# A change to a kernel

A Trainium2 kernel in Tile. Each change is traced through the code before it is run; then its result is given, and at the end why.

## The inputs

From the reference program:

~~~python
D_MODEL = 1024
BATCH = 1
SEQ = 512
DEPTH = 1
DEC_BATCH = 1
DEC_SEQ = 64
PAST_LEN = 512
CHUNK = 64
HEAD_DIM = 64
A_HEADS = 8
B_HEADS = 8
IDX_HEADS = 4
IDX_DIM = 64
TOPK_MAX = 256
ROPE_THETA = 500000.0
ROT_DIM = HEAD_DIM // 4
Q_BLOCK = 128
N_GROUPS = 4
EXPERTS_PER_GROUP = 8
N_EXPERTS = N_GROUPS * EXPERTS_PER_GROUP
TOP_K_EXPERTS = 2
D_EXPERT = 256
N_BRANCHES = 2
RMS_EPS = 1e-6
A_WIDTH = A_HEADS * HEAD_DIM
B_WIDTH = B_HEADS * HEAD_DIM
IN_WIDTH = 3 * A_WIDTH + IDX_HEADS * IDX_DIM + IDX_DIM + IDX_HEADS + 3 * B_WIDTH + N_BRANCHES * D_MODEL
kernel_name = 'hybrid_dsa_stickbreak_hmoe_stream_step'
_drawn_inputs = setup_inputs
def setup_inputs(seed: int = 0) -> dict:
    key = jax.random.key(seed)
    ks = jax.random.split(key, 26)
    def nrm(k, shape, scale=1.0):
        return jax.random.normal(k, shape, jnp.float32) * scale
    return {
        'x_prompt': nrm(ks[0], (BATCH, SEQ, D_MODEL)),
        'x_sample': nrm(ks[1], (DEC_BATCH, DEC_SEQ, D_MODEL)),
        'cache_a_k': nrm(ks[2], (DEPTH, DEC_BATCH, PAST_LEN, A_HEADS, HEAD_DIM)),
        'cache_a_v': nrm(ks[3], (DEPTH, DEC_BATCH, PAST_LEN, A_HEADS, HEAD_DIM)),
        'cache_a_kidx': nrm(ks[4], (DEPTH, DEC_BATCH, PAST_LEN, IDX_DIM)),
        'cache_b_k': nrm(ks[5], (DEPTH, DEC_BATCH, PAST_LEN, B_HEADS, HEAD_DIM)),
        'cache_b_v': nrm(ks[6], (DEPTH, DEC_BATCH, PAST_LEN, B_HEADS, HEAD_DIM)),
        'c_prompt': nrm(ks[7], (BATCH, D_MODEL)),
        'c_sample': nrm(ks[8], (DEC_BATCH, D_MODEL)),
        'w_ada': nrm(ks[9], (DEPTH, D_MODEL, 6 * D_MODEL), 0.5 * D_MODEL ** -0.5),
        'b_ada': nrm(ks[10], (DEPTH, 6 * D_MODEL), 0.02),
        'norm1_g': 1.0 + nrm(ks[11], (DEPTH, D_MODEL), 0.02),
        'w_in': nrm(ks[12], (DEPTH, D_MODEL, IN_WIDTH), D_MODEL ** -0.5),
        'qnorm_g': 1.0 + nrm(ks[13], (DEPTH, HEAD_DIM), 0.02),
        'knorm_g': 1.0 + nrm(ks[14], (DEPTH, HEAD_DIM), 0.02),
        'w_up_a': nrm(ks[15], (DEPTH, A_WIDTH, D_MODEL), A_WIDTH ** -0.5),
        'w_up_b': nrm(ks[16], (DEPTH, B_WIDTH, D_MODEL), B_WIDTH ** -0.5),
        'w_out': nrm(ks[17], (DEPTH, D_MODEL, D_MODEL), D_MODEL ** -0.5),
        'norm2_g': 1.0 + nrm(ks[18], (DEPTH, D_MODEL), 0.02),
        'w_rg': nrm(ks[19], (DEPTH, D_MODEL, N_GROUPS), D_MODEL ** -0.5),
        'b_rg': nrm(ks[20], (DEPTH, N_GROUPS), 0.01),
        'w_re': nrm(ks[21], (DEPTH, D_MODEL, N_EXPERTS), D_MODEL ** -0.5),
        'b_re': nrm(ks[22], (DEPTH, N_EXPERTS), 0.01),
        'w_e_gate': nrm(ks[23], (DEPTH, N_EXPERTS, D_MODEL, D_EXPERT), D_MODEL ** -0.5),
        'w_e_up': nrm(ks[24], (DEPTH, N_EXPERTS, D_MODEL, D_EXPERT), D_MODEL ** -0.5),
        'w_e_down': nrm(ks[25], (DEPTH, N_EXPERTS, D_EXPERT, D_MODEL), D_EXPERT ** -0.5),
    }
def setup_inputs(seed=0):
    import zlib
    import numpy as np
    out = dict(_drawn_inputs(seed))
    spreads = {}
    factors = {'cache_a_k': 2.903,
     'cache_a_kidx': 2.841,
     'cache_b_k': 8.0,
     'cache_b_v': 3.18,
     'norm1_g': 2.896,
     'qnorm_g': 8.0,
     'knorm_g': 2.926,
     'norm2_g': 5.411,
     'b_rg': 8.0,
     'b_re': 8.0}
    for name, (base, spread) in spreads.items():
        noise = np.random.default_rng([zlib.crc32(name.encode()), seed]).standard_normal(out[name].shape)
        drawn = base * np.exp(spread * noise) if base else spread * noise
        out[name] = jnp.asarray(drawn.astype(out[name].dtype))
    for name, factor in factors.items():
        out[name] = (out[name] * factor).astype(out[name].dtype)
    return out
~~~

## The kernel

This version passes the check below. Parts that the changes do not touch are left out, as marked.

~~~python
from contextlib import ExitStack
import numpy as np
import concourse.bass as bass
import concourse.tile as tile
from concourse import mybir
from concourse._compat import with_exitstack
F32 = mybir.dt.float32
F32R = mybir.dt.float32r
BF = mybir.dt.bfloat16
I32 = mybir.dt.int32
AF = mybir.ActivationFunctionType
ALU = mybir.AluOpType
# ... lines 13 to 20 left out
NT = 5
EPS = 1e-6
KD = 8
# ... lines 24 to 40 left out
def body(ctx, tc, I, O):
# ... lines 42 to 49 left out
    ps = ctx.enter_context(tc.tile_pool(name="ps", bufs=1, space=PSUM))
# ... lines 51 to 53 left out
    mm_ps, s_ps, tp_ps, av_ps = bank("mm", 2), bank("s", 3), bank("tp", 2), bank("av", 1)
# ... lines 55 to 81 left out
    w8 = ctx.enter_context(tc.tile_pool(name="w8", bufs=1, side="right"))
    V_cm, Vp = open_pool(name="V", bufs=1, side="right")
    wada = I["w_ada"][0].rearrange("(k p) n -> p k n", p=128)
# ... lines 85 to 94 left out
    hT = hTp.tile([128, KD, 1216], F32R, name="hT")
# ... lines 96 to 99 left out
    def load_x(t):
        r = rows(t)
        xt[t] = xp.tile([128, D], F32, name="x", tag="x", bufs=4)
        sp.dma_start(xt[t][:r], I["x_prompt"][0, t * 128:t * 128 + r] if t < 4 else I["x_sample"][0])
# ... lines 104 to 126 left out
        w = wa0[hf, k] = xp.tile([128, 2, 512], F32, name="wa0", tag="raw", bufs=8)
        sp.dma_start(w, wada[:, k, 0:2048].rearrange("p (v n) -> p v n", v=2)[:, :, hf * 512:(hf + 1) * 512])
    ada = {}
    def ada_part(hf, k):
        if k == 0:
            ada[hf] = av_ps("ada0")
        w, p = wa0[hf, k], ada[hf]
        for j in range(4):
            pe.matmul(p[32 * j:32 * j + 32, 0:256], cl[:, k].rearrange("p g r -> p (g r)"),
                      w[:, j // 2, (j % 2) * 256:(j % 2) * 256 + 256], start=(k == 0), stop=(k == KD - 1))
    def ada_last(hf):
        p = ada[hf]
        m = xp.tile([128, 256], F32, name="m0", tag="m0", bufs=1)
        dve.tensor_copy(m, p[:, 0:256])
        tpm = tp_ps("tpm")
        for b in range(2):
            pe.transpose(tpm[:, b * 128:(b + 1) * 128], m[:, b * 128:(b + 1) * 128], ident)
        for g in range(2):
            dve.tensor_add(mod1[:, g, :, hf * 4:hf * 4 + 4].rearrange("p v (j b) -> p v j b", j=2),
                           tpm[:, 0:256].rearrange("p (b v j r) -> p v j b r", b=2, v=2, j=2)[:, :, :, :, 16 * g],
                           prT[:, 0:16].rearrange("p (v h j b) -> p v h j b", v=2, h=2, j=2)[:, :, hf])
            dve.scalar_tensor_tensor(s1[:, g, hf * 4:hf * 4 + 4], mod1[:, g, 1, hf * 4:hf * 4 + 4], 1.0,
                                     prT[:, 48 + hf * 4:52 + hf * 4], op0=ALU.add, op1=ALU.mult)
    rope = hTp.tile([128, NT, 32], F32, name="rope")
    trib = hTp.tile([128, 192], BF, name="trib")
    trib_f = xp.tile([128, 192], F32, name="trib_f", tag="modrow", bufs=1)
    gq = hTp.tile([128, 2, 64], F32, name="gq")
    def load_weights(src, n, pool_=None, tag="raw", bufs=2):
        raw = (pool_ or w8).tile([128, src.shape[0] // 128, n], F32, name="raw", tag=tag, bufs=bufs)
        sp.dma_start(raw, src.rearrange("(k p) n -> p k n", p=128))
        return raw
    def weight_tiles(n, pool_=None, tags=("whi", "wlo"), bufs=2, kk=KD):
        return [(pool_ or w8).tile([128, kk, n], F32R, name=nm, tag=tag, bufs=bufs)
                for nm, tag in zip(("whi", "wlo"), tags)]
    def split_loaded(raw, hi, lo, a, eng):
        act.copy(hi[:, a:a + 2], raw[:, a:a + 2])
        eng.tensor_tensor(lo[:, a:a + 2], raw[:, a:a + 2], hi[:, a:a + 2].bitcast(F32), op=ALU.subtract)
    def split_weights(src, n, eng=dve):
# ... lines 165 to 171 stand in the diff
            a, b = lhs_hi(k), lhs_lo(k)
            pe.matmul(p[:, :n], a, hi[:, k, :], start=(k == 0), stop=False)
            pe.matmul(p[:, :n], a, lo[:, k, :], start=False, stop=False)
            pe.matmul(p[:, :n], b, hi[:, k, :], start=False, stop=(k == KD - 1))
    hn = {}
    def norm_in(k, eng):
        h = hn[k] = hTp.tile([128, NTOK], F32, name="h", tag="sg", bufs=4)
        for g, a, b in ((0, 0, 512), (1, 512, 576)):
            eng.tensor_scalar(h[:, a:b], xnT[:, k, a:b], s1[:, g, k:k + 1], mod1[:, g, 0, k:k + 1],
                              op0=ALU.mult, op1=ALU.add)
    def norm_hi(k):
        for g, a, b in ((0, 0, 512), (1, 512, 576)):
            act.activation(hT[:, k, a:b], xnT[:, k, a:b], AF.Identity, scale=s1[:, g, k:k + 1],
                           bias=mod1[:, g, 0, k:k + 1])
    def norm_lo(k):
        dve.tensor_sub(hT[:, k, LP:LP + 576], hn[k], hT[:, k, 0:576].bitcast(F32))
        pool.tensor_copy(hT[:, k, LS:LS + 64], hT[:, k, LP + 512:LP + 576].bitcast(F32))
    first_rows = {}
    def index_part(t, hi, lo, ks):
        p = first_rows[t] if t in first_rows else (mm_ps if t in (4, 0) else s_ps)("pj")
        first_rows[t] = p
        if t < 4:
            three(p, 324, lambda k: hT[:, k, HP + t * 128:HP + t * 128 + 128],
                  lambda k: hT[:, k, LP + t * 128:LP + t * 128 + 128], hi, lo, ks)
        else:
            for k in range(*ks):
                pe.matmul(p[:, :324], hT[:, k, HS:HS + 128], hi[:, k, :], start=(k == 0), stop=False)
                pe.matmul(p[:, :324], hT[:, k, HS:HS + 128], lo[:, k, :], start=False, stop=(k == KD - 1))
    with tc.manual_schedule(engines=ENG):
        load_x(0)
        sp.dma_start(ident, I["c_ident"])
        load_x(1)
        sp.dma_start(csil[0:8], I["c_prompt"].rearrange("o (k p) -> (o k) p", p=128))
        sp.dma_start(csil[8:16], I["c_sample"].rearrange("o (k p) -> (o k) p", p=128))
        load_x(2)
        sp.dma_start(prow[0:48], I["b_ada"].rearrange("o (k p) -> (o k) p", p=128))
        sp.dma_start(prow[48:56], I["norm1_g"].rearrange("o (k p) -> (o k) p", p=128))
        sp.dma_start(prow[56:64], I["norm2_g"].rearrange("o (k p) -> (o k) p", p=128))
# ... lines 210 to 215 left out
        hi, lo = wqk = weight_tiles(324, Vp, ("v", "v", "v"), 3)
        raw = load_weights(I["w_in"][0][:, CQI:CQI + 324], 324, Vp, "v", 3)
# ... lines 218 to 248 left out
        sp.dma_start(rope[:, 0:4, :], I["c_rope"][0:512].rearrange("(t p) c -> p t c", p=128))
        sp.dma_start(rope[0:64, 4, :], I["c_rope"][512:576])
        sp.dma_start(gq[:, 0, :], I["qnorm_g"].to_broadcast([128, 64]))
        sp.dma_start(gq[:, 1, :], I["knorm_g"].to_broadcast([128, 64]))
        sp.dma_start(trib_f, I["c_causal"])
# ... lines 254 to 261 left out
        split_loaded(raw, hi, lo, 0, dve)
        norm_hi(2)
        norm_lo(2)
        split_loaded(raw, hi, lo, 2, dve)
        norm_hi(3)
        norm_lo(3)
        split_loaded(raw, hi, lo, 4, pool)
        split_loaded(raw, hi, lo, 6, pool)
        ada_part(1, 0)
        for k in range(4):
            for t in (0, 1, 2, 3, 4):
                index_part(t, hi, lo, (k, k + 1))
                if k == 3 and t == 1:
                    ada_last(1)
                    for kk in (4, 6):
                        norm_in(kk, dve)
                    for kk in (5, 7):
                        norm_in(kk, pool)
                    for kk in range(4, 8):
                        norm_hi(kk)
                        norm_lo(kk)
            for kk in ((1, 2), (3, 4), (5, 6, 7), ())[k]:
                ada_part(1, kk)
        for k in range(4, 7):
            for t in range(5):
                index_part(t, hi, lo, (k, k + 1))
        dve.tensor_scalar(trib, trib_f, -1.0e9, None, op0=ALU.mult)
    x_cm.__exit__(None, None, None)
    w_in = I["w_in"][0]
    fillers = []
    def stacked_sum(p, n):
        u = work.tile([64, 324], F32, name="vsum", tag="vsum")
        act.copy(u[:, :n], p[64:128, :n])
        dve.tensor_add(u[:, :n], p[0:64, :n], u[:, :n])
        return u[:, :n]
    def stacked(p, n, lhs, hi, lo):
        for k in range(KD):
            pe.matmul(p[:, :n], lhs(k), hi[:, k, :], start=(k == 0), stop=False)
            pe.matmul(p[:, :n], lhs(k), lo[:, k, :], start=False, stop=(k == KD - 1))
        return stacked_sum(p, n)
    def steps(g, n=999):
        for _ in range(n):
            if next(g, "end") == "end":
                return
    pending = []
    def advance():
        for g in list(pending):
            if next(g, True):
                pending.remove(g)
    def flush():
        while pending:
            advance()
# ... lines 314 to 320 stand in the diff
        for t in (4, 0, 1, 2, 3):
            p = banks[t % 2]("pj")
            for k in range(KD):
                if t < 4:
                    three(p, 256, lambda k: hT[:, k, HP + t * 128:HP + t * 128 + 128],
                          lambda k: hT[:, k, LP + t * 128:LP + t * 128 + 128], hi, lo, (k, k + 1))
                else:
                    pe.matmul(p[:, :256], hT[:, k, HS:HS + 128], hi[:, k, :], start=(k == 0), stop=False)
                    pe.matmul(p[:, :256], hT[:, k, HS:HS + 128], lo[:, k, :], start=False, stop=(k == KD - 1))
                if k < KD - 1:
                    yield
            pending.append(handler(t, p[:, :256] if t < 4 else stacked_sum(p, 256)))
            advance()
            yield
    def project(c0, n, handler, order=(4, 0, 1, 2, 3), w=None, banks=(mm_ps, mm_ps)):
        hi, lo = w or split_weights(w_in[:, c0:c0 + n], n, pool)
        for _ in range(3):
            if fillers:
                fillers.pop(0)()
        for t in order:
            p = banks[t % 2]("pj")
            if t < 4:
                three(p, n, lambda k: hT[:, k, HP + t * 128:HP + t * 128 + 128],
                      lambda k: hT[:, k, LP + t * 128:LP + t * 128 + 128], hi, lo)
                pending.append(handler(t, p[:, :n]))
            else:
                pending.append(handler(t, stacked(p, n, lambda k: hT[:, k, HS:HS + 128], hi, lo)))
            advance()
    def three_T(p, hi, lo, cs, a, b, ks=(0, KD)):
        for k in range(*ks):
            pe.matmul(p[:, :b - a], hi[:, k, cs], hT[:, k, a:b], start=(k == 0), stop=False)
            pe.matmul(p[:, :b - a], lo[:, k, cs], hT[:, k, a:b], start=False, stop=False)
            pe.matmul(p[:, :b - a], hi[:, k, cs], hT[:, k, LP + a:LP + b], start=False, stop=(k == KD - 1))
    def project_T(w, n, dst, dst_s):
        hi, lo = w
        for _ in range(4):
            if fillers:
                fillers.pop(0)()
        for cc in range(n // 128):
            for a, b in ((0, 256), (256, 576)):
                p = mm_ps("pj")
                three_T(p, hi, lo, slice(cc * 128, cc * 128 + 128), a, b)
# ... lines 363 to 366 left out
                advance()
    def do_rope(dst, src, t, nh, eng=dve):
# ... lines 369 to 372 left out
        eng.tensor_tensor(a[:r, :nh], src[:, :, 0:16], tab[:, :, 0:16].to_broadcast([r, nh, 16]), op=ALU.mult)
        turned_ = src[:, :, 0:16].rearrange("p h (i c) -> p h i c", i=2)[:, :, ::-1]
        eng.tensor_tensor(b[:r, :nh].rearrange("p h (i c) -> p h i c", i=2), turned_,
                          tab[:, :, 16:32].rearrange("p o (i c) -> p o i c", i=2).to_broadcast([r, nh, 2, 8]), op=ALU.mult)
        eng.tensor_tensor(dst[:, :, 0:16], a[:r, :nh], b[:r, :nh], op=ALU.add)
# ... lines 378 to 383 left out
        tp = tp_ps("tpq")
# ... lines 385 to 396 left out
    def normed_handler(c, gi, out, dst_p, dst_s, both=True):
        def f(t, p):
            r = rows(t)
            if t % 2 or not both:
                y = work.tile([128, 4, 64], F32, name="yn", tag="yh", bufs=3)
            else:
                y = Wp.tile([128, 4, 64], F32, name="yn", tag="wb", bufs=3)
            src = p[:r].rearrange("p (h d) -> p h d", h=4)
            sq = Tp.tile([128, 4, 64], F32, name="sqh", tag="sqh", bufs=2)
            act.activation(sq[:r], src, AF.Square)
            dve.tensor_mul(y[:r], src, gq[:r, gi, None, :].to_broadcast([r, 4, 64]))
            ss = small.tile([128, 4], F32, name="ssh", tag="ssh")
            dve.reduce_sum(ss[:r], sq[:r], axis=AX.X)
            rs = rstd_of(ss[:r], 4, 1.0 / 64, "rsh")
            yield
            dve.tensor_mul(y[:r], y[:r], rs[:, :, None].to_broadcast([r, 4, 64]))
            do_rope(y[:r], y[:r], t, 4, pool)
            yf = y.rearrange("p h d -> p (h d)")
            if out:
                sp.dma_start(out_rows(out, t, c * 256, 256), yf[:r])
            yield
            yield
            if t < 4:
                to_T(yf, t, c if gi else None, dst_p[:, 2 * c:2 * c + 2, ..., t * 128:t * 128 + 128])
            else:
                to_T(yf, t, c, dst_s[:, 2 * c:2 * c + 2])
        return f
# ... lines 424 to 447 left out
    def qk_tiles():
        return (Tp.tile([128, 4, 2, SEQ], F32R, name="qT", tag="qT"), Tp.tile([128, 4, DEC], F32, name="qS", tag="qS"),
                Tp.tile([128, 4, SEQ], F32, name="kT", tag="kT"), Tp.tile([128, 4, DEC], F32, name="kN", tag="kN"))
    def cache_load(src):
        raw = w8.tile([128, 4, 512], F32, name="craw", tag="raw", bufs=2)
        sp.dma_start(raw, src.rearrange("o b (c p) h d -> p (o b c) (h d)", p=128))
        return raw
    def cache_pair(raw, pr):
        tp = tp_ps("tpc")
        for c in range(4):
            pe.transpose(tp[:, c * 128:(c + 1) * 128], raw[:, c, pr * 128:(pr + 1) * 128], ident)
        kc = Tp.tile([128, 512], F32, name="kc", tag="kc", bufs=2)
        act.copy(kc, tp)
        return kc
    def key_rounded(hh, kT, c, j):
        a, b = 64 * j, 64 - 64 * j
        dve.tensor_copy(hh[a:a + 64], kT[a:a + 64, c])
        dve.tensor_copy(hh[b:b + 64], hh[a:a + 64].bitcast(F32))
    def key_rest(lo, hh, kT, c):
        for j in range(2):
            a = 64 * j
            dve.tensor_sub(lo[a:a + 64], kT[a:a + 64, c], hh[j][a:a + 64].bitcast(F32))
    def keys_in_sg(kT, c, hh):
        while len(hh) < 3:
            x = hTp.tile([128, SEQ], F32R, name="kx", tag="sg", bufs=4)
            if len(hh) < 2:
                key_rounded(x, kT, c, len(hh))
            else:
                key_rest(x, hh, kT, c)
            hh.append(x)
            yield
    def keys_in_raw(kT, c, hh):
        ex = w8.tile([128, 2048], F32R, name="kx", tag="raw", bufs=2)
        hh += [ex[:, 512 * i:512 * i + 512] for i in range(3)]
        for j in range(2):
            key_rounded(hh[j], kT, c, j)
            yield
        key_rest(hh[2], hh, kT, c)
# ... lines 486 to 490 left out
        acc[t] = hTp.tile([128, NTOK], F32, name=f"acc{t}", tag="sg", bufs=4)[:, :nk]
# ... lines 492 to 496 left out
    for j in range(2):
        sp.dma_start(kir[:, :, j, :], I["cache_a_kidx"].rearrange("o b (c p) d -> p (o b c) d", p=128))
# ... lines 499 to 524 left out
        tp = tp_ps("tpi")
        pe.transpose(tp[:, 0:r], kk[:r].rearrange("p h d -> p (h d)"), ident[:r, :r])
        key_halves(kiT[:, :, t * 128:t * 128 + 128] if t < 4 else kiS[:, :, 512:576], tp[:, 0:r])
        tp = tp_ps("tpq")
# ... lines 529 to 531 left out
    def scores(t):
        r = rows(t)
        nk = (t + 1) * 128 if t < 4 else 576
        for h in range(4):
            rel = Xp.tile([128, 576], F32, name="rel", tag="rel", bufs=2)
            parts = ((0, 512), (512, 576)) if t == 4 else ((0, nk),)
            for a, b in parts:
                s = s_ps("sidx")
# ... lines 540 to 562 left out
    for t in (4, 0, 1, 2, 3):
        p = first_rows[t][:, :324]
        index_part(t, *wqk, (7, KD))
        pending.append(qk_handler(t, p if t < 4 else stacked_sum(p, 324)))
        advance()
# ... lines 568 to 571 left out
    with tc.high_priority(offset=-1000000):
# ... lines 573 to 575 left out
    def ada_filler(i, k):
        def f():
            if k == 0:
                ada_p[i] = s_ps("adas")
# ... lines 580 to 583 left out
    def ada_finish(i, p):
        m = ada_rows(p, Wp)
        br = Wp.tile([128, 512], F32, name="brow", tag="brow", bufs=1)
        for j in range(4):
            sp.dma_start(br[32 * j:32 * j + 32, :],
                         I["b_ada"][:, 2048 * (i + 1) + 512 * j:2048 * (i + 1) + 512 * (j + 1)].to_broadcast([32, 512]))
        dve.tensor_add(m, m, br)
        if i == 1:
            g2row = Wp.tile([64, 512], F32, name="g2row", tag="brow", bufs=1)
            for j in range(2):
                sp.dma_start(g2row[32 * j:32 * j + 32, :],
                             I["norm2_g"][:, 512 * j:512 * (j + 1)].to_broadcast([32, 512]))
# ... lines 596 to 599 left out
    def transposed(E, nk, copy):
        tp = tp_ps("tpe")
# ... lines 602 to 604 left out
        PT = Wp.tile([128, 640], F32, name="PT", tag="PT", bufs=3)
        copy(PT[:, :nk], tp[:, :nk])
        return PT
    def transposed_s(E):
        PT = Wp.tile([128, 640], F32, name="PT", tag="PT", bufs=3)
        tp = tp_ps("tpe")
        for c in range(4):
            pe.transpose(tp[:, c * 128:(c + 1) * 128], E[:, c * 128:(c + 1) * 128], ident)
        act.copy(PT[:, :512], tp)
        tp = tp_ps("tpe")
        pe.transpose(tp[:64, :128], E[:, 512:576], ident)
        act.copy(PT[:64, 512:640], tp[:64, :128])
        return PT
    def mix(items, fill, total, lags, after={}):
        weight = sum(it[1] for it in items)
        done, due, n = 0, 0.0, len(items)
        def more(w):
            nonlocal done, due
            due += w * total / weight / 2
            k = int(due) - done
            if k > 0:
                steps(fill, k)
                done += k
        for i in range(n + lags[-1]):
            w = items[i][1] if i < n else 0
            for st, lag in reversed(list(enumerate(lags[:-2]))[1:]):
                if 0 <= i - lag < n:
                    items[i - lag][0][1](st)
            if 0 <= i - lags[-2] < n:
                items[i - lags[-2]][0][2]()
            if i < n:
                items[i][0][0]()
            more(w)
            if 0 <= i - lags[-1] < n:
                items[i - lags[-1]][0][3]()
            more(w)
            if i in after:
                after[i]()
        steps(fill)
    def out_bank(t):
        return av_ps("o")
    def mix_prompt(c, qT, hh, v, oT, probs, then):
        st = {}
        def head(t, j):
            nk = (t + 1) * 128
            def scores():
                if t == 3 and j == 0:
                    steps(hh["next"])
                k = hh[c]
                s = s_ps("sa")
                qs = slice(t * 128, (t + 1) * 128)
                pe.matmul(s[:, :nk], qT[:, c, j, qs], k[j][:, :nk], start=True, stop=False)
                pe.matmul(s[:, :nk], qT[64 * j:64 * j + 64, c, j, qs], k[2][64 * j:64 * j + 64, :nk],
                          start=False, stop=not probs["mask"])
                if probs["mask"]:
                    pe.matmul(s[:, nk - 128:nk], identb, trib[:, 0:128], start=False, stop=True)
                st["e", t, j] = probs["f"](t, nk, [s], 0)
                next(st["e", t, j])
# ... lines 663 to 669 stand in the diff
                st["pt", t, j] = transposed(st["x", t, j], nk, probs["copy"][j])
            def values():
                if j == 0:
                    return
                if t == 3:
                    st["o"] = out_bank(t)
                o = st["o"]
                for kc in range(t + 1):
                    for i in range(2):
                        pe.matmul(o[64 * i:64 * i + 64, t * 128:(t + 1) * 128],
                                  v[:, kc, (2 * c + i) * 64:(2 * c + i + 1) * 64],
                                  st["pt", t, i][:, kc * 128:(kc + 1) * 128], start=(kc == 0), stop=(kc == t))
                if t == 0:
# ... lines 683 to 689 stand in the diff
            for c in range(4):
                for j in range(2):
                    pe.matmul(s2[64 * j:64 * j + 64, c * 64:(c + 1) * 64], qS[64 * j:64 * j + 64, c],
                              kN[64 * j:64 * j + 64, c], start=True, stop=not probs["mask"])
                if probs["mask"]:
                    pe.matmul(s2[:, c * 64:(c + 1) * 64], identb, trib[:, 128:192], start=False, stop=True)
            st["pre"] = probs["pre"](s2)
# ... lines 697 to 704 stand in the diff
                    pe.matmul(s[64 * j:64 * j + 64, :], qS[64 * j:64 * j + 64, c],
                              st["k", c][64 * j:64 * j + 64], start=True, stop=True)
# ... lines 707 to 713 stand in the diff
                st["pt", c] = transposed_s(st["x", c])
# ... lines 715 to 721 stand in the diff
                        h = 2 * c + j
                        lhs = (vc[:, kc] if kc < 4 else v[0:64, 4])[:, h * 64:(h + 1) * 64]
                        pe.matmul(o[64 * j:64 * j + 64, c * 64:(c + 1) * 64], lhs,
                                  PT[:w, kc * 128 + 64 * j:kc * 128 + 64 * j + 64], start=(kc == 0), stop=(kc == 4))
                if c == 3:
                    dve.tensor_copy(oT[:, :, 512:576], o[:, 0:256].rearrange("p (c q) -> p c q", c=4))
            return (scores, middle, turn, values), 12 if probs["mask"] else 5
        return [pair(c) for c in range(4)]
    def softmax_pre(s2):
        x2 = Wp.tile([128, 2, 256], F32, name="x2", tag="pre", bufs=1)
        dve.tensor_copy(x2[:, 0], s2[:, 0:256])
        return x2
    turns = [0]
    def softmax_probs(t, nk, s, c):
        turns[0] += 1
        X = Wp.tile([128, 577], F32, name="X", tag="wa" if turns[0] % 2 else "wb", bufs=3)
        mn = small.tile([128, 2], F32, name="mn", tag="mn")
        n0 = min(nk, 512)
        dve.tensor_tensor_reduce(X[:, :n0], s[0][:, :n0], sel[t][:, :n0], op0=ALU.add, op1=ALU.min,
                                 scale=-0.125, scalar=3.0e38, accum_out=mn[:, 0:1])
        m = mn[:, 0:1]
        if t == 4:
            dve.tensor_tensor_reduce(X[:, 512:576], s[1][:, 0, c * 64:(c + 1) * 64], sel[t][:, 512:576], op0=ALU.add,
                                     op1=ALU.min, scale=-0.125, scalar=mn[:, 0:1], accum_out=mn[:, 1:2])
            m = mn[:, 1:2]
        yield
        sm = small.tile([128, 2], F32, name="sm", tag="sm")
        act.activation(X[:, :nk], X[:, :nk], AF.Exp, bias=m, scale=-1.0, accum_out=sm[:, 0:1])
        yield
        dve.reciprocal(sm[:, 1:2], sm[:, 0:1])
        pool.tensor_tensor(X[:, :nk], X[:, :nk], sm[:, 1:2].to_broadcast([128, nk]), op=ALU.mult)
        yield X
    def stick_pre(s2):
        kb = Wp.tile([128, 2, 256], F32, name="kbp", tag="pre", bufs=1)
        act.activation(kb[:, 0], s2[:, 0:256], AF.Sigmoid, scale=-0.125)
        act.activation(kb[:, 1], s2[:, 0:256], AF.Sigmoid, scale=0.125)
        return kb
    def stick_probs(t, nk, s, c):
        K = Wp.tile([128, 577], F32, name="K", tag="wa", bufs=3)
        B = Wp.tile([128, 576], F32, name="B", tag="wb", bufs=3)
# ... lines 762 to 773 left out
    pa = {"mask": False, "f": softmax_probs, "pre": softmax_pre, "copy": (act.copy, dve.tensor_copy)}
    pb = {"mask": True, "f": stick_probs, "pre": stick_pre, "copy": (act.copy, dve.tensor_copy)}
    def o_tile(name):
        return v_tile(name)[:, 0:4 * NTOK].rearrange("p (c q) -> p c q", c=4)
    qbT, qbS, kbT, kbN = qk_tiles()
    vb = v_tile("vb").rearrange("p (t c) -> p t c", t=NT)
    for c in range(2):
        project(CKB + 256 * c, 256, plain_handler(c, "bk", kbT, kbN))
    for c in range(2):
        project(CVB + 256 * c, 256, v_handler(c, "bv", vb))
    def load_in(c0):
        return load_weights(w_in[:, c0:c0 + 256], 256)
    def split_in(raw):
        w = weight_tiles(256)
        steps(conv_g(raw, w, pool))
        return w
    def v_load(src):
        vc = w8.tile([128, 4, 512], F32, name="vc", tag="raw", bufs=2)
        sp.dma_start(vc, src.rearrange("o b (c p) h d -> p (o b c) (h d)", p=128))
        return vc
    wq = [split_in(load_in(CQB + 256 * c)) for c in range(2)]
    while fillers:
        fillers.pop(0)()
    raws = [load_in(CVA + 256 * c) for c in range(2)]
    project_T(wq[0], 256, qbT[:, 0:2], qbS[:, 0:2])
    wva = [split_in(raws[0])]
    rawB = cache_load(I["cache_b_k"])
    project_T(wq[1], 256, qbT[:, 2:4], qbS[:, 2:4])
    wva.append(split_in(raws[1]))
    vcB = v_load(I["cache_b_v"])
    flush()
    va = v_tile("va").rearrange("p (t c) -> p t c", t=NT)
    obT = o_tile("obT")
    def next_keys(make, kT):
        def f(c, hh):
            hh[c] = []
            return make(kT, c, hh[c]) if c < 4 else iter(())
        return f
    def gates(pc, nm, ghi, glo, sg):
        for cc in range(2):
            if pc and (nm, cc) == ("b", 1):
                sgt = Gp.tile([128, NTOK], F32, name="sg", tag="sg", bufs=1)
            else:
                sgt = hTp.tile([128, NTOK], F32, name="sg", tag="sg", bufs=4)
            sg[nm, cc] = sgt
            for a, b in ((0, 256), (256, 576)):
                p = mm_ps("pg")
                for k in range(KD):
                    three_T(p, ghi, glo, slice(cc * 128, cc * 128 + 128), a, b, (k, k + 1))
                    if k < KD - 1:
                        yield
                act.activation(sgt[:, a:b], p[:, :b - a], AF.Sigmoid)
                yield
    with tc.manual_schedule(engines=ENG):
        later = {}
        def fill_b():
            yield from project_g(wva[0], v_handler(0, "av", va))
            w = later["ka0"] = weight_tiles(256)
            cv, pj = conv_g(later["raw_ka0"], w), project_g(wva[1], v_handler(1, "av", va))
            for i, _ in enumerate(pj):
                if i % 6 == 5:
                    steps(cv, 1)
                yield
        def load_ka():
            later["raw_ka0"] = load_in(CKA)
        def load_ka1():
            later["raw_ka1"] = load_in(CKA + 256)
        then = next_keys(keys_in_sg, kbT)
# ... lines 842 to 848 stand in the diff
        flush()
        qaT, qaS, kaT, kaN = qk_tiles()
        def weave_conv(pj, raw):
            w = weight_tiles(256)
            cv = conv_g(raw, w)
            for i, _ in enumerate(pj):
                if i % 8 == 7:
                    steps(cv, 1)
            return w
        raw_q0 = load_in(CQA)
        wka1 = weave_conv(project_g(later["ka0"], normed_handler(0, 1, "ak", kaT, kaN), (mm_ps, s_ps)), later["raw_ka1"])
        raw_q1 = load_in(CQA + 256)
        wqa0 = weave_conv(project_g(wka1, normed_handler(1, 1, "ak", kaT, kaN), (mm_ps, s_ps)), raw_q0)
# ... lines 862 to 892 stand in the diff
    ohl = {}
    for nm, src in (("b", obT), ("a", oaT)):
        hl = Gp.tile([128, 2, 4, NTOK], F32R, name="o" + nm + "hl")
        act.copy(hl[:, 0], src)
        dve.tensor_sub(hl[:, 1], src, hl[:, 0].bitcast(F32))
        ohl[nm] = hl
    V_cm.__exit__(None, None, None)
    T8p = ctx.enter_context(tc.tile_pool(name="T8", bufs=4, side="right"))
    G1_cm, G1p = open_pool(name="G1", bufs=1, side="right")
    def bcast(pool_, v, g, tag):
        b = pool_.tile([128, D], F32, name=f"bc{v}{g}", tag=tag)
        sp.dma_start(b, mod_d[g, v:v + 1, :].to_broadcast([128, D]))
        return b
    g1 = [bcast(G1p, 0, 0, "g1p"), bcast(G1p, 0, 1, "g1s")]
    def t8(t, shape, name):
        return T8p.tile(shape, F32R, name=name, tag="t8" if t < 4 else "t4", bufs=4 if t < 4 else 1)
    order = (4, 0, 1, 2, 3)
    pos = {t: i for i, t in enumerate(order)}
    mT = [t8(t, [128, KD, 256 if t < 4 else 128], f"mT{t}") for t in range(NT)]
    zrow = Gp.tile([128, D], F32, name="zrow")
    pool.memset(zrow, 0.0)
    zero_rows = [O["y"][NTOK + 128 * i:NTOK + 128 * i + 128] for i in range(2)]
    for pc in range(4):
        sg = first if pc == 0 else {}
        for nm, g0 in (("a", 0), ("b", 1024)):
            if pc:
                steps(gates(pc, nm, *split_weights(w_in[:, CG + g0 + pc * 256:CG + g0 + pc * 256 + 256], 256), sg))
            for _ in range(2 if pc == 0 else 1):
                if zero_rows:
                    sp.dma_start(zero_rows.pop(), zrow)
        for nm, up in (("a", I["w_up_a"][0]), ("b", I["w_up_b"][0])):
            uhi, ulo = split_weights(up[:, pc * 256:pc * 256 + 256], 256)
            o = ohl[nm]
            for cc in range(2):
                cs = slice(cc * 128, (cc + 1) * 128)
                for a, b in ((0, 256), (256, 576)) if pc < 3 else ((256, 576), (0, 256)):
                    p = mm_ps("pu")
                    n = b - a
# ... lines 931 to 945 left out
    w_out = I["w_out"][0]
# ... lines 947 to 949 left out
        raw = w8.tile([128, KD, 256], F32, name="raw", tag="raw", bufs=2)
        sp.dma_start(raw, w_out[:, pc * 256:(pc + 1) * 256].rearrange("(k p) n -> p k n", p=128))
        raw_out.append(raw)
    def split_out():
        raw = raw_out.pop(0)
        hi = w8.tile([128, KD, 256], F32R, name="whi", tag="whi", bufs=2)
        lo = w8.tile([128, KD, 256], F32R, name="wlo", tag="wlo", bufs=2)
        wo.append((hi, lo))
        for a in range(0, KD, 2):
            act.copy(hi[:, a:a + 2], raw[:, a:a + 2])
        for a in range(0, KD, 2):
            dve.tensor_tensor(lo[:, a:a + 2], raw[:, a:a + 2], hi[:, a:a + 2].bitcast(F32), op=ALU.subtract)
# ... lines 962 to 967 left out
    for t in order:
        y[t] = E1.tile([128, D], F32, name="y", tag="wy", bufs=5)
        sp.dma_start(y[t][:rows(t)], I["x_prompt"][0, t * 128:(t + 1) * 128] if t < 4 else I["x_sample"][0])
    Z_cm, Zp = open_pool(name="Zp", bufs=1)
    wr = Yp.tile([128, KD, 36], F32, name="wr")
    sp.dma_start(wr[:, :, 0:4], I["w_rg"][0].rearrange("(k p) n -> p k n", p=128))
    sp.dma_start(wr[:, :, 4:36], I["w_re"][0].rearrange("(k p) n -> p k n", p=128))
    brt = Yp.tile([128, 36], F32, name="brt")
    sp.dma_start(brt[:, 0:4], I["b_rg"].to_broadcast([128, 4]))
    sp.dma_start(brt[:, 4:36], I["b_re"].to_broadcast([128, 32]))
    tri = Yp.tile([128, 128], BF, name="tri")
    trif = work.tile([128, 128], F32, name="trif", tag="yh", bufs=3)
    sp.dma_start(trif, I["c_tri"])
# ... lines 981 to 1015 left out
    def router_shift():
        pc_ = s_ps("cst")
# ... lines 1018 to 1023 left out
        for g in range(2):
            pb_ = s_ps("cstb")
# ... lines 1026 to 1028 left out
    def out_part(t, pc, w, ks=(0, KD), p=None):
        hi, lo = w
        p = mm_ps("po") if p is None else p
        if t < 4:
            three(p, 256, lambda k: mT[t][:, k, 0:128], lambda k: mT[t][:, k, 128:256], hi, lo, ks)
            if ks[1] < KD:
                return p
        u = p[:, 0:256] if t < 4 else stacked(p, 256, lambda k: mT[t][:, k, :], hi, lo)
# ... lines 1037 to 1057 left out
        tp = (bank_ or tp_ps)("tph")
# ... lines 1059 to 1077 left out
    def gain(t, a2, parts):
# ... lines 1079 to 1081 left out
        for eng, a, b in parts:
            eng.tensor_tensor(h_[t][:r, a:b], y[t][:r, a:b], a2[:r, a:b], op=ALU.mult)
# ... lines 1084 to 1088 left out
    def shift_turns(t, sh2):
# ... lines 1090 to 1096 left out
        for eng, a in ((dve, 0), (pool, 64)):
            hv = [h2[t][:, i].rearrange("q (k p) -> q p k", k=KD)[:, a:a + 64] for i in range(2)]
            act.copy(hv[0], hp[:, a:a + 64])
            if eng is dve:
                low = hv
            else:
                eng.tensor_tensor(hv[1], hp[:, a:a + 64], hv[0].bitcast(F32), op=ALU.subtract)
        yield
        dve.tensor_tensor(low[1], hp[:, 0:64], low[0].bitcast(F32), op=ALU.subtract)
    def halves(t, cut):
# ... lines 1107 to 1110 left out
        for eng, a, b in ((dve, 0, cut), (pool, cut, D)):
# ... lines 1112 to 1114 left out
            parts.append((eng, ps_, hv))
            yield
        for eng, ps_, hv in parts:
            if t < 4:
                eng.tensor_tensor(hv[1], hp[:, ps_], hv[0].bitcast(F32), op=ALU.subtract)
            else:
                eng.tensor_tensor(hv[0][64:128], hp[:64, ps_], hv[0][:64].bitcast(F32), op=ALU.subtract)
# ... lines 1122 to 1169 left out
    def ranks(p):
        rk = rks[p] = s_ps("rk")
# ... lines 1172 to 1229 left out
    def slot_table():
        hot, rhs = table
        tb = s_ps("tb")
# ... lines 1233 to 1241 left out
    wg_ = I["w_e_gate"][0].rearrange("e (p k) f -> e p k f", k=KD)
    wu_ = I["w_e_up"][0].rearrange("e (p k) f -> e p k f", k=KD)
    wd_ = I["w_e_down"][0].rearrange("e (p k) d -> e p k d", k=2)
# ... lines 1245 to 1247 left out
    def ring_tile(k, n, name):
        parts, tag = ring[turnstile[0] % len(ring)]
        turnstile[0] += 1
        if parts == 2:
            return [E1.tile([128, k // 2, n], F32, name=name, tag=tag, bufs=5 if tag == "wy" else 4) for _ in range(2)]
        w = (w8 if parts else E2).tile([128, k, n], F32, name=name, tag=tag, bufs=2 if parts else 1)
        return [w[:, a * k // 2:(a + 1) * k // 2] for a in range(2)]
    def expert_tiles(e, tags=None):
        out, todo = [], []
        for i, (nm, src, k, n) in enumerate((("g", wg_, KD, FE), ("u", wu_, KD, FE), ("d", wd_, 2, D))):
# ... lines 1258 to 1268 left out
    def load(todo):
        for _, _, w, src in todo:
# ... lines 1271 to 1275 left out
    def weave(*gens):
        gens = list(gens)
        while gens:
            for g in list(gens):
                if next(g, "end") == "end":
# ... lines 1281 to 1299 left out
    def gathered_T(base, n, oh=None):
        xTs = [Ep.tile([128, KD, 128], F32, name="xT", tag="xT", bufs=3) for _ in range((n + 127) // 128)]
# ... lines 1302 to 1304 left out
        for kp in range(4):
            p = mm_ps("pxg")
# ... lines 1307 to 1313 left out
            for i, xT in enumerate(xTs):
# ... lines 1315 to 1322 left out
    def expert_parts(xT, c0, w, wp, ws, out, gw=None):
        gu = s_ps("gu")
# ... lines 1325 to 1343 left out
        dn = s_ps("dn")
# ... lines 1345 to 1357 left out
    def put_rows(ye, idx_ap, e=None):
        st = pool.indirect_dma_start(out=y_rows, out_offset=bass.IndirectOffsetOnAxis(ap=idx_ap, axis=0),
# ... lines 1360 to 1362 left out
        for p, o in enumerate(puts):
            if (e - p) % 4:
                tc.declare_no_dep(st.ins, o.ins, reason="experts of different groups never share a row")
        puts.append(st)
# ... lines 1367 to 1369 left out
    with tc.manual_schedule(engines=ENG):
# ... lines 1371 to 1374 left out
        for i, t in enumerate(order):
# ... lines 1376 to 1393 left out
        chain, slot, both = iter(()), iter(()), ((dve, 0, 640), (pool, 640, D))
        for i, t in enumerate(order[1:4]):
# ... lines 1396 to 1468 left out
        turn(3, 6, 8, s_ps)
        first = [tp_ps("pxg"), tp_ps("pxg"), mm_ps("pxg"), mm_ps("pxg")]
        columns_part(first, 0, 1, hots["oh"], (0, 4))
        logits(3, 6, 8)
        columns_part(first, 0, 1, hots["oh"], (4, KD))
# ... lines 1474 to 1477 left out
        chain4, slot, weights = choose(4), slots(3), choice_weights()
        rk, rk4 = ranks(3), ranks(4)
        steps(rk, 1)
        columns_part(first, 1, 2, hots["oh"])
        for _ in range(9):
# ... lines 1483 to 1486 left out
        columns_part(first, 2, 3, hots["oh"])
# ... lines 1488 to 1490 left out
        columns_part(first, 3, 4, hots["oh"])
# ... lines 1492 to 1499 left out
        columns_part(first, 4, 5, hots["oh"])
        xTs = [Ep.tile([128, KD, 128], F32, name="xT", tag="xT", bufs=3) for _ in range(2)]
        for i in range(2):
            for kp in range(4):
                evac(kp, xTs[i][:, 2 * kp:2 * kp + 2],
                     first[kp].rearrange("p (k c) -> p k c", k=2)[:, :, 128 * i:128 * i + 128])
# ... lines 1506 to 1517 left out
    def overflow_blocks():
        pc_ = s_ps("cnt")
# ... lines 1520 to 1566 left out
    with tc.For_i(0, nov, 1) as it:
# ... lines 1568 to 1574 left out
        tb = s_ps("tbo")
# ... lines 1576 to 1589 left out
_INS = ['x_prompt', 'x_sample', 'cache_a_k', 'cache_a_v', 'cache_a_kidx', 'cache_b_k', 'cache_b_v', 'c_prompt',
# ... lines 1591 to 1612 left out
def kernel(**inputs):
    import concourse.bacc as bacc
    from concourse.bass_utils import run_bass_kernel_spmd
    nc = bacc.Bacc("TRN2", target_bir_lowering=False, num_devices=1)
    arrays, I, O = {}, {}, {}
    feeds = {n: np.ascontiguousarray(inputs[n]) for n in _INS}
    feeds.update(_constants())
    for n, a in feeds.items():
        arrays["in_" + n] = a
        I[n] = nc.dram_tensor("in_" + n, a.shape, mybir.dt.from_np(a.dtype), kind="ExternalInput").ap()
# ... lines 1623 to 1625 left out
    with tile.TileContext(nc) as tc:
        body(tc, I, O)
    r = run_bass_kernel_spmd(nc, [arrays], core_ids=[0])
    y = r.results[0]["out_y"]
    return (y[None, :SEQ], y[None, SEQ:NTOK]) + tuple(r.results[0]["out_" + n] for n, _ in _OUTS[1:])
~~~

## The check

Each version is built for the chip and then run in the instruction-level simulator with its race detector on. The run must end, and the outputs must be finite and agree with the reference within bounds. A version can fail by a data race, a semaphore race, a deadlock, NaN or inf, wrong values, a read of memory that it has not written, or a refusal by the build. The simulator fills memory that was never written with NaN and refuses most reads of bytes that still belong to an earlier tile. Tile gives a tile its slot at its first write; tiles of one tag take their slots in the order in which the code first writes them, while other ready work may be reordered; a deadlock over slots is found when the kernel is built.

## Change 1, to the kernel above

~~~diff
--- before.py
+++ after.py
@@ -165,7 +165,7 @@
         raw = load_weights(src, n)
         hi, lo = weight_tiles(n, kk=src.shape[0] // 128)
         for a in range(0, raw.shape[1], 2):
-            split_loaded(raw, hi, lo, a, eng)
+            split_loaded(raw, hi, lo, a, eng if a > 2 else dve)
         return hi, lo
     def three(p, n, lhs_hi, lhs_lo, hi, lo, ks=(0, KD)):
         for k in range(*ks):
@@ -314,7 +314,7 @@
     def conv_g(raw, w, eng=dve):
         hi, lo = w
         for a in range(0, KD, 2):
-            split_loaded(raw, hi, lo, a, eng)
+            split_loaded(raw, hi, lo, a, eng if a > 2 else dve)
             yield
     def project_g(w, handler, banks=(mm_ps, mm_ps)):
         hi, lo = w
@@ -663,7 +663,7 @@
                 if t == 0:
                     if j == 0:
                         hh["next"] = then(c + 1, hh)
-                    steps(hh["next"], 2 - j if probs["mask"] else 9)
+                    steps(hh["next"], 2 - j if c < 1 or probs["mask"] else 9)
             def middle(_):
                 st["x", t, j] = next(st["e", t, j])
             def turn():
@@ -683,7 +683,7 @@
                     dve.tensor_copy(oT[:, c, 0:512], o)
             return (scores, middle, turn, values), (4, 5, 6, 7)[3 - t]
         return [head(t, j) for t in range(3, -1, -1) for j in range(2)]
-    def mix_sample(qS, kN, raw, vc, v, oT, probs):
+    def mix_sample(qS, kN, cached, v, oT, probs):
         st = {}
         def first():
             s2 = s_ps("s2")
@@ -697,8 +697,8 @@
         def pair(c):
             def scores():
                 if c == 0:
-                    st["k", 0] = cache_pair(raw, 0)
-                    st["k", 1] = cache_pair(raw, 1)
+                    st["k", 0] = cache_pair(cached[0], 0)
+                    st["k", 1] = cache_pair(cached[0], 1)
                     first()
                 s = s_ps("ss")
                 for j in range(2):
@@ -707,7 +707,7 @@
                 st["e", c] = probs["f"](4, 576, [s, st["pre"]], c)
                 next(st["e", c])
                 if 0 < c < 3:
-                    st["k", c + 1] = cache_pair(raw, c + 1)
+                    st["k", c + 1] = cache_pair(cached[0], c + 1)
             def middle(_):
                 st["x", c] = next(st["e", c])
             def turn():
@@ -715,7 +715,7 @@
             def values():
                 if c == 0:
                     st["o"] = out_bank(4)
-                o, PT = st["o"], st["pt", c]
+                o, PT, vc = st["o"], st["pt", c], cached[1]
                 for kc in range(5):
                     w = 128 if kc < 4 else 64
                     for j in range(2):
@@ -842,7 +842,7 @@
         hh = {}
         hh["next"] = then(0, hh)
         steps(hh["next"], 3)
-        items = mix_sample(qbS, kbN, rawB, vcB, vb, obT, pb)
+        items = mix_sample(qbS, kbN, (rawB, vcB), vb, obT, pb)
         for c in range(4):
             items += mix_prompt(c, qbT, hh, vb, obT, pb, then)
         mix(items, fill_b(), 80, (0, 1, 3, 4), after={4: load_ka, 8: load_ka1})
@@ -862,31 +862,44 @@
         raw_ga = load_in(CG)
         wqa1 = weave_conv(project_g(wqa0, normed_handler(0, 0, None, qaT, qaS), (mm_ps, s_ps)), raw_q1)
         raw_gb = load_in(CG + 1024)
-        wga = weave_conv(project_g(wqa1, normed_handler(1, 0, None, qaT, qaS), (mm_ps, s_ps)), raw_ga)
-        rawA = cache_load(I["cache_a_k"])
         oaT = o_tile("oaT")
         first = {}
         def fill_a():
             w = weight_tiles(256)
-            cv = conv_g(raw_gb, w)
-            for i, _ in enumerate(gates(0, "a", *wga, first)):
+            cv = conv_g(raw_ga, w)
+            for i, _ in enumerate(project_g(wqa1, normed_handler(1, 0, None, qaT, qaS, False), (mm_ps, mm_ps))):
+                if i % 8 == 7:
+                    steps(cv, 1)
+                yield
+            wb = weight_tiles(256)
+            cv = conv_g(raw_gb, wb)
+            for i, _ in enumerate(gates(0, "a", *w, first)):
+                if i % 3 == 2:
+                    advance()
                 if i % 3 == 0:
                     steps(cv, 1)
                 yield
-            yield from gates(0, "b", *w, first)
+            yield from gates(0, "b", *wb, first)
         fill = fill_a()
-        while pending:
-            steps(fill, 6)
+        for _ in range(3):
+            steps(fill, 5)
             advance()
-        vcA = later["vc"] = v_load(I["cache_a_v"])
-        then = next_keys(keys_in_raw, kaT)
+        in_sg, in_raw = next_keys(keys_in_sg, kaT), next_keys(keys_in_raw, kaT)
+        def then(c, hh):
+            return (in_sg if c < 2 else in_raw)(c, hh)
         hh = {}
-        def keys_0():
-            hh["next"] = then(0, hh)
-        items = mix_sample(qaS, kaN, rawA, vcA, va, oaT, pa)
+        hh["next"] = then(0, hh)
+        steps(hh["next"], 3)
+        items = []
         for c in range(4):
             items += mix_prompt(c, qaT, hh, va, oaT, pa, then)
-        mix(items, fill, 36, (0, 1, 2, 4, 5), after={3: keys_0})
+        cached = [None, None]
+        def load_k():
+            cached[0] = cache_load(I["cache_a_k"])
+        def load_v():
+            cached[1] = v_load(I["cache_a_v"])
+        items += mix_sample(qaS, kaN, cached, va, oaT, pa)
+        mix(items, fill, 76, (0, 1, 2, 4, 5), after={23: load_k, 31: load_v})
     W_cm.__exit__(None, None, None)
     T_cm.__exit__(None, None, None)
     G_cm, Gp = open_pool(name="Gp", bufs=1)
~~~

### Trace

1. Hunks in order.
- `split_weights` and `conv_g`: the subtracts for a = 0, 2 go to `dve`; tags whi, wlo, raw.
- `mix_prompt`: `steps(hh["next"], 2 - j if c < 1 or probs["mask"] else 9)`, key pacing.
- `mix_sample`: takes `cached`, read late; tags raw, kc.
- B call: passes `(rawB, vcB)`.
- A section: the `wqa1` projection moves into `fill_a` with `both=False` (tag yh) and banks `mm_ps`; the raw_ga conversion moves with it. Keys for c = 0, 1 go to sg, for c = 2, 3 to raw. Prompt items come before sample items. The cache loads run after items 23 and 31, and the total becomes 76.

2. Engine swap. The `eng.tensor_tensor(lo..., raw..., hi...)` operands are all SBUF, and the operation is unchanged. VectorE may read and write SBUF, so the swap is legal. For a `w_up` block, `raw.shape[1]` is 4, so a = 0, 2 both go to dve. Each slice of lo is still written once.

3. Does any handler from `wqa0` remain unfinished when the A mix starts? `normed_handler` has three yields, so it takes four advances, the fourth running `to_T`. `project_g` order is 4, 0, 1, 2, 3 with one advance per tile. At its end t=4 and t=0 are finished, t=1 lacks 1, t=2 lacks 2, t=3 lacks 3. The loop `for _ in range(3): steps(fill, 5); advance()` gives three, and `fill` gives another at its step 8. qaT[:, 0:2] is therefore written before item 0 reads columns 384 to 512.

4. Is qaT[:, 2:4] written before heads c = 2 read it? Those heads start at item 16.
- `project_g` yields 7 + 1 = 8 times per tile, 40 in all. The preamble takes 15.
- Step 40 appends t=3 and advances it once. Step 41 is gates i = 0. `if i % 3 == 2: advance()` fires at i = 2, 5, 8, which are steps 43, 46, 49. The advance at step 49 is the fourth for t=3, so it runs `to_T`.
- Weights: each c has 2(4+5+6+7) = 44; four give 176; the sample adds 4 × 5 = 20; total 196.
- After items 0 to 15, due = 88 × 76 / 196 = 34.12, so 34 steps are done: 15 + 34 = 49.
- In item 15 the second `more` brings due from 32.77 to 34.12, running steps 48 and 49. Item 16's `scores` comes in the next trip.
The write precedes the read by exactly zero spare steps, but the count is fixed when the program is traced, with 0.12 of slack in due. Tile then makes the read wait on the write.

5. Tag yh with three buffers. With `both=False`, each y is born at its first advance and last read at its fourth. `advance` walks the oldest first, so `to_T` of the oldest is issued before the newest y's first write; three are enough. When fill's t=4 is born at step 8, only wqa0's t=3 still holds yh, t=2 being in wb and finishing in the same pass. wb is free of y tiles before `softmax_probs` uses it.

6. Tag sg, four buffers. Keys c=0 take three at `steps(hh["next"], 3)`. Item 6 (t=0, j=0) runs two steps after its own matmuls: the first new key takes the free fourth slot, the second the slot of `hh[0][0]`, whose last reader is item 6 itself. Item 7 runs one step into the slot of `hh[0][1]`, read last by item 7. Could a gate tile, which lives past the attention, get between? The first gate write is at gates i = 7, step 48, mix step 33, in item 15 after its scores. At that point no later key uses sg, and c=1's readers are all issued. The four gate tiles can take the four slots.

7. Tag raw, two buffers, first-write order ga, gb, kx2, kx3, craw, vc.
- raw_ga converts at project_g i = 7, 15, 23, 31, finished at step 32 (mix step 17); kx2 is first written at item 14, where about 28 mix steps have run.
- raw_gb converts at gates i = 0, 3, 6, 9, finished at step 50 (mix step 35), early in c=2; kx3 starts at item 22.
- craw comes `after` 23, the last head of c=2, and takes kx2's slot. vc comes `after` 31, the last head of c=3, and takes kx3's slot.
Every wait points at an instruction issued earlier, so no cycle forms over the in-order queues.

8. Late reads of `cached`. Item 32 calls `cache_pair(cached[0], 0)`, set after 23. `values` of item 32 runs at i = 37 and reads `cached[1]`, set after 31. Neither is None.

9. Tags whi and wlo, two buffers. `w` takes wqa0's pair, whose projection was issued in `weave_conv`. `wb` takes wqa1's pair; its first write is at gates i = 0, after `project_g` has ended. `gates(0, "a", *w...)` begins at step 41, with w complete at step 32; gates "b" begins 32 yields later, with wb complete at i = 9.

10. PSUM. `mm_ps` has two banks, used by `project_g` and then gates, never interleaved; handlers read p in the advance right after the last matmul. `out_bank` has one buffer: each c opens it at t=3 and copies it out at t=0, and the sample opens it at i = 37. Values of item 31 run at i = 36, so the copy is issued before. PT with three buffers: the third is first written by a turn before the pair's values, and a fourth only one trip later.

11. Remaining names. `then(4, hh)` reaches `in_raw`, giving `iter(())`. oaT is only named earlier; its first write is still in values. `to_T`, the rope temporaries and part of `keys_in_raw` are left out and untouched.

12. Weighing. No fault was found. The riskiest access is item 16's read of `qT[:, c, j, qs]` for t=3, closed by `if i % 3 == 2: advance()` at i = 8 on mix step 34, just before it. The forecast is that the change passes, with that zero-margin count and the unprinted helpers as the doubt left.

Verdict before the run: it passes the check (chance of passing: 85 in 100).

### Result

The version passed the check.

## Why change 1 passed

A near version deadlocked:

~~~text
DeadlockException: Deadlock detected!
Tile sg_4244 (needed by I-4337, InstActivation from kernel.py::825) is waiting for a slot of tag 'sg' (without tag= or offset=, a tile's tag is its name) of pool 'hT' (bufs=4); all of that tag's slots are held by kx_4288, kx_4291, kx_4328, sg_4103.
Tile tpe_4391 (needed by I-4392, InstMatmult from kernel.py::604) is waiting for a slot of tag 'tp' of pool 'ps' (bufs=2); all of that tag's slots are held by tpe_4346, tpe_4370.
If the tiles on a line above must be live at the same time, raise bufs= for their tag or give some of them another tag.
  line 1639, in kernel: with tile.TileContext(nc) as tc:
~~~

From that version to this one:

~~~diff
--- before.py
+++ after.py
@@ -882,6 +882,6 @@
             yield from gates(0, "b", *wb, first)
         fill = fill_a()
-        while pending:
-            steps(fill, 6)
+        for _ in range(3):
+            steps(fill, 5)
             advance()
         in_sg, in_raw = next_keys(keys_in_sg, kaT), next_keys(keys_in_raw, kaT)
~~~

The place most easily broken is tag sg of pool hT: four slots shared by the attention keys and the gate tiles, with gate activations in a fixed order on ScalarE.

In the near version `while pending:` stops only when no handler is left. fill appends handlers at steps 8, 16, 24, 32 and 40, so the loop runs to step 48. Step 48 is gates i = 7, the first gate write: sg_4103 takes a slot before any key. The three c = 0 keys fill the other slots. Items 6 and 7 write the c = 1 keys kx_4288, kx_4291 and kx_4328 into slots that c = 0 releases. Step 64, mix step 16, falls in item 7's second `more` and issues I-4337, which needs a slot for sg_4244. The kx slots fall free only after the score matmuls of items 14 and 15. On TensorE those come after transposes that need the exponentials of items 7 and later and the `act.copy` calls of items 4 and later, and these stand behind I-4337 on ScalarE's queue. The tpe line is likely that same blocked queue: tpe_4391 waits for an earlier transpose to be copied out.

`for _ in range(3):` with `steps(fill, 5)` stops at step 15, still inside the projection. The first gate write becomes mix step 33, in item 15 after the last score reads of the sg keys. The rule, from code and message: an in-order engine must not wait for a slot whose release depends on its own later work.

On a chip. No chip run of this version is shown, and a pass in the simulator leaves that open.

The trace in hindsight. Step 6 decided it: it asked whether a gate tile could come between the keys, and closed that with the first gate write at step 48, mix step 33, after item 15's scores. The recount agrees: 81 × 76 / 196 = 31.41 after item 14, 84.5 gives 32.77, 88 gives 34.12. Step 4's margin also holds, with `to_T` for t=3 at step 49. Step 12 ranked that margin above the sg order on which the near version failed, and did not name the 15-step preamble as its guard. The pass settles, in the simulator, the doubt about the left-out helpers such as `to_T` and part of `keys_in_raw`.

To carry over. When filler work that takes slots of a shared tag is woven into an in-order schedule, count how far the filler has run before the other users' first writes. A drain loop whose filler refills its own list can run much further than the list's starting length suggests.
